# A change to a kernel

A Trainium2 kernel in raw Bass. Each change is traced through the code before it is run; then its result is given, and at the end why.

## The inputs

From the reference program:

~~~python
D_MODEL = 1024
BATCH = 1
SEQ = 256
DEPTH = 2
N_MIXERS = 2
N_CONV_LAYERS = (DEPTH + 1) // 2
N_MLA_LAYERS = DEPTH // 2
N_DENSE_LAYERS = (DEPTH + 1) // 2
N_MOE_LAYERS = DEPTH // 2
CONV_WIDTH = 3
N_HEADS = 8
QK_NOPE_DIM = 128
QK_ROPE_DIM = 64
QK_HEAD_DIM = QK_NOPE_DIM + QK_ROPE_DIM
V_HEAD_DIM = 128
Q_LORA_RANK = 384
KV_LORA_RANK = 256
ROPE_THETA = 10000.0
Q_BLOCK = 128
D_FF_DENSE = 2816
N_EXPERTS = 8
TOP_K = 2
D_FF_EXPERT = 2048
EPS = 1e-6
DEPTH_2 = 1
CHUNK = 64
MEM_LEN = 256
FOX_HEADS = 8
FOX_HEAD_DIM = 64
FOX_WIDTH = FOX_HEADS * FOX_HEAD_DIM
POOL_WIDTH = D_MODEL - FOX_WIDTH
POOL_WINDOWS = (2, 4, 8, 16)
POOL_GROUPS = len(POOL_WINDOWS)
POOL_GROUP_DIM = POOL_WIDTH // POOL_GROUPS
IN_COLS = 3 * FOX_WIDTH + POOL_WIDTH + FOX_HEADS
MEM_HEADS = 4
MEM_HEAD_DIM = 128
MEM_WIDTH = MEM_HEADS * MEM_HEAD_DIM
D_FF = ((-(-8 * D_MODEL // 3) + 255) // 256) * 256
_drawn_inputs = setup_inputs
def setup_inputs(seed=0):
    out = dict(first_inputs(seed))
    for name, value in second_inputs(seed + 1).items():
        if name != "x":
            out[name + "_2"] = value
    return out
def setup_inputs(seed=0):
    import zlib
    import numpy as np
    out = dict(_drawn_inputs(seed))
    spreads = {}
    factors = {'mla_q_a_norm': 8.0,
     'mla_kv_a_norm': 6.504,
     'mla_q_norm': 8.0,
     'mla_k_norm': 7.701,
     'g_q_fox_2': 6.218,
     'g_k_fox_2': 8.0,
     'g_mem_q_2': 8.0,
     'g_mem_kv_2': 8.0,
     'g_q_mem_2': 8.0,
     'g_k_mem_2': 8.0,
     'g_ffn_2': 8.0}
    for name, (base, spread) in spreads.items():
        noise = np.random.default_rng([zlib.crc32(name.encode()), seed]).standard_normal(out[name].shape)
        drawn = base * np.exp(spread * noise) if base else spread * noise
        out[name] = __import__('jax').numpy.asarray(drawn.astype(out[name].dtype))
    for name, factor in factors.items():
        out[name] = (out[name] * factor).astype(out[name].dtype)
    return out
~~~

## The kernel

This version passes the check below. Parts that the changes do not touch are left out, as marked.

~~~python
from contextlib import ExitStack
import concourse.bass as bass
import numpy as np
from concourse import mybir
P = 128
F32 = mybir.dt.float32
F32R = mybir.dt.float32r
I32 = mybir.dt.int32
ALU = mybir.AluOpType
ACT = mybir.ActivationFunctionType
AX = mybir.AxisListType
D = 1024
KD = D // P
T = 2
S = T * P
HALF = 512
# ... lines 17 to 19 left out
FF_GROUPS = [(i * HALF, min(HALF, FF - i * HALF)) for i in range(-(-FF // HALF))]
# ... lines 21 to 25 left out
HEADS, NOPE, ROPE = 8, 128, 64
QK = NOPE + ROPE
# ... lines 28 to 33 left out
QUARTERS = FE // HALF
EXPERT_CHUNKS = GU_CHUNKS + FE // (2 * P)
SLOT_ROWS = E * P
FOX_HEADS, FOX_DIM = 8, 64
FOX = FOX_HEADS * FOX_DIM
# ... lines 39 to 48 left out
UQ_GROUPS = HEADS // 2
NORM_BANKS = {p: (4, 5, 6, 7) for p in ("conv", "ffn1", "mla", "fox", "memkv", "mem")}
NORM_BANKS |= {p: (6, 7, 4, 5) for p in ("moe", "ffn2")}
OUT_BANKS = ((0, 2), (4, 5))
# ... lines 53 to 61 stand in the diff
    c[:, C_IDENT:C_IDENT + P] = row == col
    c[:, C_MASK:C_MASK + P] = np.where(col <= row, 0.0, NEG)
    c[:, C_BEFORE:C_BEFORE + P] = row < col
    c[:, C_UPTO:C_UPTO + P] = row <= col
    c[:, C_ONES:C_ONES + P] = 1.0
    c[:, C_IOTA:C_IOTA + P] = col
    c[:, C_FREQ:C_FREQ + ROPE // 2] = np.float32(10000.0) ** (
# ... lines 69 to 76 stand in the diff
        for t in range(T):
            then = t * P + np.arange(P)[:, None]
            inside = (then <= now) & (then > now - w)
            bands[:, g, t] = inside / np.minimum(now + 1, w) - (then == now)
    bands = np.concatenate([bands[:, :, 0], bands[:, :, 1, P:]], axis=2)
    return c, bands.reshape(P, -1)
GAINS = [
    ("norm_mix0", 8), ("norm_ffn0", 8), ("conv_w", 24), ("norm_mix1", 8), ("norm_ffn1", 8), ("q_a", 3), ("kv_a", 2),
    ("q_nope", 1), ("k_nope", 1), ("g_mix_2", 8), ("g_q_fox", 1), ("g_k_fox", 1), ("pool_scale", 4),
    ("g_mem_q", 8), ("g_mem_kv", 8), ("g_q_mem", 1), ("g_k_mem", 1), ("g_ffn_2", 8)]
GAIN_AT = {name: sum(n for _, n in GAINS[:i]) for i, (name, _) in enumerate(GAINS)}
N_GAINS = sum(n for _, n in GAINS)
def weight_stream(A):
# ... lines 90 to 94 left out
    def wide(name, w, k):
        return [(name, rows(w, k0, 2, 0, D), 2, D) for k0 in range(0, k, 2)]
# ... lines 97 to 102 left out
    for half in range(2):
        for part in (1, 2, 0):
            first += tall("conv_in", A["conv_w_in"][0], KD, part * D + half * HALF, HALF)
# ... lines 106 to 110 left out
    for q in range(2):
        first.append(("mla_ukv", rows(A["mla_w_ukv"][0], 0, KKV, q * D, D), KKV, D))
# ... lines 113 to 116 left out
    for q in range(4):
        last += tall("fox_in", A["w_in_2"][0], KD, q * HALF, HALF)
    for q in range(2):
        last += tall("mem_kv", A["w_mem_kv_2"][0], KD, q * HALF, HALF)
    last += wide("fox_out", A["w_out_2"][0], KD)
    last += tall("mem_q", A["w_mem_q_2"][0], KD, 0, HALF)
# ... lines 123 to 128 left out
def expert_chunk(A, e, c, down_by_half):
# ... lines 130 to 133 left out
    if down_by_half:
        half, q = by_half(j)
        v = w[bass.ds(e, 1), 4 * q * P:4 * (q + 1) * P, half * HALF:(half + 1) * HALF]
        return v.rearrange("e (p i) n -> p (e i) n", i=4), 4, HALF
    v = w[bass.ds(e, 1), 2 * j * P:2 * (j + 1) * P, :]
    return v.rearrange("e (p i) n -> p e (i n)", i=2), 1, 2 * D
def build(nc, A, out, upto=None):
    slots_in = nc.dram_tensor("moe_slots_in", (SLOT_ROWS + 2 * S, D), F32, kind="Internal").ap()
    slots_out = nc.dram_tensor("moe_slots_out", (E, P, D), F32, kind="Internal").ap()
# ... lines 143 to 150 left out
    with ExitStack() as ctx:
        sems = {}
        def sem(name):
            if name not in sems:
                sems[name] = ctx.enter_context(nc.semaphore(name))
            return sems[name]
# ... lines 157 to 161 left out
        x = sb("x", [P, T, D])
# ... lines 163 to 166 left out
        junk = sb("junk", [P, T, D], mybir.dt.bfloat16)
        const = sb("const", [P, C_END])
        gain = sb("gain", [P, N_GAINS])
# ... lines 170 to 177 left out
        forget_w = sb("forget_w", [P, KD, FOX_HEADS])
        forget_hi = sb("forget_hi", [P, KD, FOX_HEADS], F32R)
        forget_lo = sb("forget_lo", [P, KD, FOX_HEADS], F32R)
        forget_b = sb("forget_b", [P, FOX_HEADS])
# ... lines 182 to 188 left out
        ident = const[:, C_IDENT:C_IDENT + P]
        causal = sb("causal", [P, 2, P], mybir.dt.bfloat16)
        earlier = const[:, C_BEFORE:C_BEFORE + P]
        upto_now = const[:, C_UPTO:C_UPTO + P]
        ones = const[:, C_ONES:C_ONES + P]
        iota = const[:, C_IOTA:C_IOTA + P]
        M = {}
# ... lines 196 to 201 left out
        region(gain_rows=[P, P], conv_c=[P, T, HALF], conv_v=[P, T, HALF], conv_b=[P, T, HALF],
# ... lines 203 to 206 left out
        for p in ("ffn1", "ffn2"):
            region(**{p + "_silu": [P, T, HALF], p + "_act": [P, T, HALF],
# ... lines 209 to 217 left out
        region(moe_g=[P, D], h=[P, T, D],
               gT_hi=([P, KD, P], F32R), gT_lo=([P, KD, P], F32R), e_act=[P, QUARTERS, HALF],
               eT_hi=([P, FE // P, P], F32R), eT_lo=([P, FE // P, P], F32R), y=[P, D], rows_in=[P, D], back=[P, 2 * T - 1, D],
               pick=[P, T, P], put=[P, S], logitsT=[E, S], rt=[P, 20, T, E], rc=[P, 8, T],
               slot_of=[P, T, 2 * E], gate_of=[P, T, 2 * E], most=[P, 2],
               row_f=[P, 4, 2, T], row_to=([P, 2, T], I32), row_from=([P, 2, T], I32), mix=[P, 2, T],
               ahead_of=[P, T, E, E], least=[P, E, E])
        memory = dict(memT_hi=([P, KD, S], F32R), memT_lo=([P, KD, S], F32R), m_ss=[P, T], m_root=[P, T],
                      m_rinv=[P, T], mh_ss=[P, 2, T, MEM_HEADS], mh_root=[P, 2, T, MEM_HEADS],
# ... lines 227 to 233 stand in the diff
        region(mkv_=[P, T, 2 * MEM], **{name + "_": spec for name, spec in memory.items()},
               mkT=[P, MEM_HEADS, S], mq=[P, T, MEM], mqT=[P, MEM_HEADS, S], mem_tmp=[P, 5 * HALF])
        def scratch(v, width):
# ... lines 237 to 239 left out
        M["fox_p"], M["fox_pT"] = scratch(M["fox_tmp"], 3 * P)
        M["mem_p"], M["mem_pT"] = scratch(M["mem_tmp"], 4 * P)
        bank = [ctx.enter_context(nc.psum_tensor(f"bank{i}", [P, HALF], F32)) for i in range(8)]
# ... lines 243 to 275 left out
        def split_high(i, e, stream):
# ... lines 277 to 285 left out
            nc.scalar.activation(w_hi[:, slot, :n], raw_of(i, stream)[:, :n], ACT.Copy).then_inc(stream.high, 1)
# ... lines 287 to 293 left out
        heads = {"mla": HEADS, "fox": FOX_HEADS, "mem": MEM_HEADS}
# ... lines 295 to 320 left out
        def g(name, k=0):
            return gain[:, GAIN_AT[name] + k:GAIN_AT[name] + k + 1]
# ... lines 323 to 334 left out
        def _(sp):
            sp.dma_start(ident, A["shape_const"][:, :P]).then_inc(sem("loaded_ident"), 16)
# ... lines 337 to 340 left out
            for i, (_, view, k, n) in enumerate(first[:min(ENDS1, MOE0)]):
                load(i, W1, view, k, n)
                if i == 1:
                    sp.dma_start(const[:, P:], A["shape_const"][:, P:]).then_inc(sem("loaded_const"), 16)
            if "moe" in parts:
                def store_rows(e):
                    sp.wait_ge(sem("moe_y"), 1 + e)
# ... lines 348 to 380 left out
            for half in range(2):
                sp.wait_ge(sem("x_updated"), before(parts[-1], "x_updated") + 2 * half + 2)
                cols = slice(half * HALF, (half + 1) * HALF)
# ... lines 384 to 387 left out
        def _(pool):
# ... lines 389 to 393 left out
            at = GAIN_AT
# ... lines 395 to 399 left out
            def load_pair(name, src):
                for half in (0, 1):
                    pool.dma_start(rows[at[name]:at[name] + 1, half * FOX_DIM:(half + 1) * FOX_DIM],
# ... lines 403 to 413 left out
            load_pair("g_k_fox", A["g_k_fox_2"])
# ... lines 415 to 421 left out
            small(forget_w[:, :, :], A["w_in_2"][0][:, 3 * FOX + HALF:].rearrange("(k p) h -> p k h", p=P), "forget")
            small(forget_b[:, :], A["b_forget_2"][0:1, :].partition_broadcast(P), "forget")
            if "moe" in parts:
# ... lines 425 to 438 left out
                for choice in range(2):
                    for t in range(T):
                        pool.indirect_dma_start(
                            returned(choice, t), None, slots_out.rearrange("e p d -> (e p) d"),
                            bass.IndirectOffsetOnAxis(ap=M["row_from"][:, choice, t:t + 1], axis=0))\
# ... lines 444 to 455 stand in the diff
                small(M["bands"][:, :, :].rearrange("p g s -> p (g s)"), A["shape_bands"], "pool")
                small(M["w_pool"][:, :, :], A["w_pool_2"][0].rearrange("g c d -> c g d"), "pool")
        @block.scalar
        def _(act):
# ... lines 460 to 471 left out
            def norm(p, src, ready, gname, hi, ss, rt, between=None):
                table(ACT.Sqrt)
                for b in range(4):
                    act.wait_ge(sem("xT_turned"), before(p, "xT_turned") + b + 1)
                    for j in range(2):
                        k = 2 * b + j
                        ins = A_(hi[:, k, :], bank[NORM_BANKS[p][b]][:, j * S:(j + 1) * S], ACT.Copy, scale=g(gname, k))
# ... lines 479 to 483 left out
            def mean_square(p, src, ss, rt):
# ... lines 485 to 488 left out
                A_(rt[:, :], ss[:, :], ACT.Sqrt, bias=eps[:, :], scale=1.0 / D).then_inc(sem("root"), 1)
            def ffn(p, w):
# ... lines 491 to 494 left out
                def act_high(group):
                    nonlocal turned
                    for j in range(FF_GROUPS[group][1] // S):
                        act.wait_ge(sem("act_turned"), before(p, "act_turned") + turned + 1)
                        b = 4 + 2 * (group % 2) + j
                        A_(hi[:, 2 * turned:2 * turned + 2, :].rearrange("p k s -> p (k s)"), bank[b][:, :],
                           ACT.Copy).then_inc(sem("act_high"), 1)
                        turned += 1
                i = first_chunk
                for group, (_, n) in enumerate(FF_GROUPS):
# ... lines 505 to 509 left out
                    for t in range(T):
                        ins = A_(M[p + "_silu"][:, t, :n], bank[t][:, :n], ACT.Silu, scale=rinv[:, t:t + 1])
# ... lines 512 to 517 left out
            def attention(p, n_heads, blocks, scale, turn, value_part, filler=None, turned=0):
                st, p_, pT = M[p + "_st"], M[p + "_p"], M[p + "_pT"]
                width = blocks[-1][1]
                def exps(h):
# ... lines 522 to 524 left out
                    for t, (a, b) in enumerate(blocks):
                        ins = A_(p_[:, h % 2, a:b], bank[SCORE_BANKS[p][h % 2]][:, a:b], ACT.Exp,
                                 bias=st[:, h % 2, 1, t:t + 1], scale=scale(t, h), accum_out=st[:, h % 2, 2, t:t + 1])
                    ins.then_inc(sem("exps_done"), 1)
                def copy_turned(h):
# ... lines 530 to 532 left out
                    A_(pT[:, h % 2, :], bank[7][:, :width], ACT.Copy).then_inc(sem("pT"), 1)
                def value_high(h):
                    act.wait_ge(sem("values_in_psum"), before(p, "values_in_psum") + h + 1)
                    dst, src = value_part(h, xT_hi)
                    A_(dst, src, ACT.Copy).then_inc(sem("value_high"), 1)
# ... lines 538 to 546 left out
            A_(gain[:, :KD], bank[0][:, :KD], ACT.Copy).then_inc(sem("gains_ready"), 1)
# ... lines 548 to 551 left out
            A_(gain[:, KD:], bank[7][:, KD:N_GAINS], ACT.Copy).then_inc(sem("gains_ready"), 1)
# ... lines 553 to 557 left out
            A_(nsin[:, :, :], sin[:, :, :], ACT.Copy, scale=-1.0).then_inc(sem("rope_tables"), 1)
# ... lines 559 to 565 left out
            def conv_v_turned(half):
                for j in range(2):
                    act.wait_ge(sem("conv_v_turned"), 2 * half + j + 1)
                    k = 4 * half + 2 * j
                    A_(M["vT"][:, k:k + 2, 2:], bank[4 + j][:, :].rearrange("p (k s) -> p k s", k=2),
                       ACT.Copy).then_inc(sem("conv_vT"), 1)
# ... lines 572 to 589 left out
            if "mla" in parts:
# ... lines 591 to 594 left out
                def latents_high(b):
                    act.wait_ge(sem("mla_c_turned"), b + 1)
                    for at_, k in enumerate(LATENTS[b]):
                        gk = g("q_a", k) if k < KQ else g("kv_a", k - KQ)
                        ins = A_(M["cT_hi"][:, k, :], bank[4 + b][:, at_ * S:(at_ + 1) * S], ACT.Copy, scale=gk)
                    ins.then_inc(sem("mla_c_high"), 1)
                for j in range(2):
                    used(w1, i + 2 * j + 1)
                    for t in range(T):
                        ins = A_(dn[:, t, j * n:(j + 1) * n], bank[2 * j + t][:, :n], ACT.Copy,
                                 scale=rinv[:, t:t + 1])
# ... lines 606 to 615 left out
                A_(M["c_root"][:, 0:2], M["c_ss"][:, 0:2], ACT.Sqrt, bias=eps[:, :], scale=1.0 / Q_RANK)
                A_(M["c_root"][:, 2:4], M["c_ss"][:, 2:4], ACT.Sqrt, bias=eps[:, :], scale=1.0 / KV_RANK)\
# ... lines 618 to 633 left out
                for t in range(T):
                    ins = A_(M["qk_root"][:, t, HEADS:], M["qk_ss"][:, t, HEADS:], ACT.Sqrt, bias=M["k_bias"][:, t:t + 1],
                             scale=1.0 / QK)
                ins.then_inc(sem("mla_qk_root"), 1)
                w1.ahead(start_of["mla_uq"])
                def turn(h):
# ... lines 640 to 642 left out
                    A_(M["qkT"][:, h % 2, :S], bank[4][:, :S], ACT.Copy, scale=g("q_nope"))
                    A_(M["qkT"][:, h % 2, S:], bank[4][:, S:], ACT.Copy, scale=g("k_nope")).then_inc(sem("mla_qkT"), 1)
                in_junk = D // QK
                for pair in range(UQ_GROUPS):
                    act.wait_ge(W1.used, start_of["mla_uq"] + pair + 1)
                    for t in range(T):
                        ins = A_(q[:, t, pair * 2 * QK:(pair + 1) * 2 * QK], bank[2 * (pair % 2) + t][:, :2 * QK], ACT.Copy,
                                 scale=M["c_rinv"][:, t:t + 1])
# ... lines 651 to 654 left out
                    for h in (2 * pair, 2 * pair + 1):
                        for t in range(T):
                            at_ = HALF + ((h - in_junk) * T + t) * QK
# ... lines 658 to 662 left out
                A_(M["qk_root"][:, :, :HEADS], M["qk_ss"][:, :, :HEADS], ACT.Sqrt, bias=eps[:, :], scale=1.0 / QK)\
# ... lines 664 to 667 left out
                          lambda h, o: (o[:, h, :], bank[1][:, :S]), split_out, 1)
                w1.ahead(start_of["mla_out"] + 3)
            if "moe" in parts:
                h_, rt, rc = M["h"], M["rt"], M["rc"]
# ... lines 672 to 678 stand in the diff
                ins.then_inc(sem("moe_exp"), 1)
                def job_high(number, b, dst):
                    act.wait_ge(sem("moe_job"), number + 1)
                    A_(dst.rearrange("p k s -> p (k s)"), bank[b][:, :], ACT.Copy).then_inc(sem("moe_job_high"), 1)
# ... lines 683 to 690 left out
                def expert(e):
# ... lines 692 to 709 left out
                    for half in range(2):
                        ins = A_(M["y"][:, half * HALF:(half + 1) * HALF], bank[half][:, :], ACT.Copy)
                    ins.then_inc(sem("moe_y"), 1)
                def expert_put(e, n, number, job, last):
                    for c in range(EXPERT_CHUNKS):
# ... lines 715 to 721 left out
                        if c == 22:
# ... lines 723 to 727 left out
                            A_(M["y"][:, :HALF], bank[0][:, :], ACT.Copy).then_inc(sem("moe_y"), 1)
                    act.wait_ge(W1.used, MOE0 + EXPERT_CHUNKS + EXPERT_CHUNKS * e)
                    A_(M["y"][:, HALF:], bank[1][:, :], ACT.Copy).then_inc(sem("moe_y"), 1)
                for half in range(2):
                    act.wait_ge(sem("moe_job"), half + 1)
                    for k in range(4 * half, 4 * half + 4):
                        ins = A_(M["gT_hi"][:, k, :], bank[6 + half][:, k % 4 * P:(k % 4 + 1) * P], ACT.Copy,
                                 scale=g("norm_ffn1", k))
# ... lines 736 to 749 left out
            if "fox" in parts:
                act.wait_ge(W1.used, MOE0 + E * EXPERT_CHUNKS + over * (E * EXPERT_CHUNKS))
                w2.ahead(-AHEAD)
                z, cs = M["z"], M["cs"]
                norm("fox", x, x_ready["fox"], GAIN_OF["fox"], xT_hi, sumsq, root, lambda: w2.ahead(1 - AHEAD))
                act.wait_ge(sem("loaded_forget"), 32)
                A_(forget_hi[:, :, :], forget_w[:, :, :], ACT.Copy).then_inc(sem("forget_high"), 1)
                act.wait_ge(sem("rinv"), before("fox", "rinv") + 1)
                for j in range(2):
                    used(w2, 2 * j + 1)
                    for t in range(T):
                        ins = A_(z[:, t, j * HALF:(j + 1) * HALF], bank[2 * j + t][:, :], ACT.Copy,
                                 scale=rinv[:, t:t + 1])
# ... lines 763 to 766 left out
                for t in range(T):
                    A_(M["fox_tmp"][:, t * 2 * FOX:(t + 1) * 2 * FOX], z[:, t, :2 * FOX], ACT.Square)\
                        .then_inc(sem("fox_head_squares"), 1)
                act.wait_ge(sem("fox_sums"), T)
                A_(M["f_root"][:, :, :], M["f_ss"][:, :, :], ACT.Sqrt, bias=eps[:, :], scale=1.0 / FOX_DIM)\
                    .then_inc(sem("fox_qk_root"), 1)
                act.wait_ge(sem("forget_abs"), 1)
                A_(cs[:, 2, :, :], cs[:, 1, :, :], ACT.Exp).then_inc(sem("forget_exp"), 1)
                act.wait_ge(sem("forget_exp"), 1)
                A_(cs[:, 3, :, :], cs[:, 2, :, :], ACT.Ln, bias=ones[:, 0:1]).then_inc(sem("forget_ln"), 1)
                w2.ahead(start_of["mem_kv"] - 3)
# ... lines 778 to 790 stand in the diff
                    return o[rows_, h // 2, :], bank[0][rows_, :S]
                def beside(h):
                    if 1 <= h <= len(WINDOWS):
                        act.wait_ge(sem("pool_mapped"), h)
                        A_(xT_hi[:, KD // 2 + h - 1, :], bank[5][:, :S], ACT.Copy, scale=g("pool_scale", h - 1))\
                            .then_inc(sem("pool_high"), 1)
                    if h < len(WINDOWS):
# ... lines 798 to 800 left out
                        A_(M["mixed"][:, :], bank[4][:, :S], ACT.Copy).then_inc(sem("pool_mixed_copied"), 1)
                    if h in SPLIT_BESIDE:
                        w2.ahead(start_of["mem_kv"] + SPLIT_BESIDE.index(h))
                    if h == 5:
                        act.wait_ge(W2.used, start_of["mem_kv"] + 2)
                        for t in range(T):
                            ins = A_(M["mkv"][:, t, :MEM], bank[2 + t][:, :], ACT.Copy, scale=M["m_rinv"][:, t:t + 1])
                        ins.then_inc(sem("mem_k_done"), 1)
                attention("fox", FOX_HEADS, [(0, P), (P, 3 * P)], lambda t, h: FOX_DIM ** -0.5, lambda h: None, fox_value,
# ... lines 810 to 814 left out
                def memory_root(j):
                    act.wait_ge(sem("mem_sums"), j + 1)
                    A_(M["mh_root"][:, j, :, :], M["mh_ss"][:, j, :, :], ACT.Sqrt, bias=eps[:, :], scale=1.0 / MEM_DIM)\
                        .then_inc(sem("mem_qk_root"), 1)
                def turned_pairs(dst, gname, signal, name):
                    for k in range(MEM_HEADS // 2):
                        act.wait_ge(sem(signal), k + 1)
                        A_(dst[:, 2 * k:2 * k + 2, :], bank[4 + k][:, :].rearrange("p (h s) -> p h s", h=2), ACT.Copy,
                           scale=g(gname)).then_inc(sem(name), 1)
                act.wait_ge(sem("mem_k_done"), 1)
                act.wait_ge(sem("value_low"), before("fox", "value_low") + FOX_HEADS)
# ... lines 826 to 830 left out
            if "mem" in parts:
# ... lines 832 to 835 left out
                for t in range(T):
                    ins = A_(mq[:, t, :], bank[t][:, :], ACT.Copy, scale=rinv[:, t:t + 1])
# ... lines 838 to 849 left out
        def _(dve):
# ... lines 851 to 878 left out
            def residual(p, w, last_chunk, halves_apart=False):
                w.ahead(last_chunk + 1 - AHEAD if halves_apart else last_chunk)
                for half in range(2):
# ... lines 882 to 885 left out
                    for t in range(T):
                        xs = x[:, t, half * HALF:(half + 1) * HALF]
# ... lines 888 to 1015 left out
            if "mla" in parts:
# ... lines 1017 to 1063 left out
                def rotate_queries(pair):
                    dve.wait_ge(sem("mla_q_done"), pair + 1)
                    heads_ = slice(2 * pair, 2 * pair + 2)
# ... lines 1067 to 1090 left out
                def turn(h):
# ... lines 1092 to 1097 left out
                    for half in range(2):
                        rows_ = slice(ROPE * half, ROPE * (half + 1))
# ... lines 1100 to 1114 left out
            if "moe" in parts:
# ... lines 1116 to 1161 left out
                def rows_of_choices():
                    per_expert = iota[:, :E].unsqueeze(1).broadcast_to([P, T, E])
                    row, to, here, from_ = (M["row_f"][:, j, :, :] for j in range(4))
# ... lines 1165 to 1320 left out
            if "fox" in parts:
                z, cs = M["z"], M["cs"]
                w2.ahead(-AHEAD)
                norm("fox", lambda: w2.ahead(1 - AHEAD))
                dve.wait_ge(sem("forget_high"), 1)
                V.tensor_tensor(forget_lo[:, :, :], forget_w[:, :, :], forget_hi[:, :, :].bitcast(F32), ALU.subtract)\
                    .then_inc(sem("forget_low"), 1)
                w2.ahead(1)
# ... lines 1329 to 1335 stand in the diff
                    dve.wait_ge(sem("fox_head_squares"), t + 1)
                    V.tensor_reduce(M["f_ss"][:, t, :],
                                    M["fox_tmp"][:, t * 2 * FOX:(t + 1) * 2 * FOX].rearrange("p (h d) -> p h d", h=2 * FOX_HEADS),
                                    AX.X, ALU.add).then_inc(sem("fox_sums"), 1)
                dve.wait_ge(sem("forget_logits"), 1)
                for t in range(T):
                    ins = V.scalar_tensor_tensor(cs[:, 0, t, :], bank[7][:, S + t * FOX_HEADS:S + (t + 1) * FOX_HEADS],
                                                 rinv[:, t:t + 1], forget_b[:, :], ALU.mult, ALU.add)
                link(ins)
                link(V.tensor_scalar(cs[:, 4, :, :], cs[:, 0, :, :], -1.0, None, ALU.mult))
                V.tensor_tensor(cs[:, 1, :, :], cs[:, 0, :, :], cs[:, 4, :, :], ALU.min).then_inc(sem("forget_abs"), 1)
                inverse("fox_qk_root", "fox_qk_rinv", 1, M["f_rinv"][:, :, :], M["f_root"][:, :, :])
                for t in range(T):
                    zh = z[:, t, :2 * FOX].rearrange("p (h d) -> p h d", h=2 * FOX_HEADS)
                    ins = V.tensor_tensor(zh, zh, per_feature(M["f_rinv"][:, t, :], FOX_DIM), ALU.mult)
                    ins.then_inc(sem("fox_heads_ready"), 1)
                dve.wait_ge(sem("forget_ln"), 1)
                V.scalar_tensor_tensor(cs[:, 5, :, :], cs[:, 0, :, :], 0.0, cs[:, 3, :, :], ALU.min, ALU.subtract)\
                    .then_inc(sem("forget_log"), 1)
                def fox_group(j):
                    used(w2, 2 * j + 1)
                    for t in range(T):
                        ins = V.tensor_scalar(z[:, t, j * HALF:(j + 1) * HALF], bank[2 * (j % 2) + t][:, :],
                                              rinv[:, t:t + 1], None, ALU.mult)
                    ins.then_inc(sem("fox_vp_done"), 1)
# ... lines 1361 to 1369 stand in the diff
                        dve.wait_ge(sem("pool_high"), h)
                        V.scalar_tensor_tensor(xT_lo[:, KD // 2 + h - 1, :], bank[5][:, :S], g("pool_scale", h - 1),
                                               xT_hi[:, KD // 2 + h - 1, :].bitcast(F32), ALU.mult, ALU.subtract)\
                            .then_inc(sem("pool_low"), 1)
                    if h in SPLIT_BESIDE:
                        w2.ahead(start_of["mem_kv"] + SPLIT_BESIDE.index(h))
                def opposite(h, to, best):
                    return V.tensor_scalar(to, best, -(FOX_DIM ** -0.5), None, ALU.mult)
                def fox_value(h, o):
                    rows_ = slice(FOX_DIM * (h % 2), FOX_DIM * (h % 2 + 1))
                    return o[rows_, h // 2, :], bank[0][rows_, :S]
                attention("fox", FOX_HEADS, [(0, P), (P, 3 * P)], opposite, lambda h: None, fox_value, beside)
# ... lines 1382 to 1399 left out
            if "mem" in parts:
# ... lines 1401 to 1407 left out
                def opposite(h, to, best):
                    return V.tensor_tensor(to, best, M["mq_scale"][:, 1, :, h], ALU.mult)
# ... lines 1410 to 1415 left out
        def _(pe):
            mm, turn_ = nc.tensor.matmul, nc.tensor.transpose
# ... lines 1418 to 1421 left out
            def three(dst, a_hi, a_lo, b_hi, b_lo, start, stop):
                mm(dst, a_hi, b_hi, start=start, stop=False)
                mm(dst, a_hi, b_lo, start=False, stop=False)
                return mm(dst, a_lo, b_hi, start=False, stop=stop)
            def tall(w, i, e, xh, xl, k0, kn, n, banks, start, stop, tokens=T, turned_for=None):
                wh, wl = weights(w, i, e)
                for k in range(kn):
                    if turned_for and k % 2 == 0:
                        pe.wait_ge(sem("xT_low"), before(turned_for, "xT_low") + (k0 + k) // 2 + 1)
                    for t in range(tokens):
                        tok = slice(t * P, (t + 1) * P)
# ... lines 1433 to 1436 left out
            def wide(w, i, e, xh, xl, k0, banks, start, stop, tokens=T, halves_signal=None):
                wh, wl = weights(w, i, e)
                for half in range(2):
                    for k in range(2):
                        for t in range(tokens):
                            tok = slice(t * P, (t + 1) * P)
                            cols = slice(k * D + half * HALF, k * D + (half + 1) * HALF)
# ... lines 1444 to 1461 left out
            def out_half(w, i, k0, half, start, stop):
                wh, wl = weights(w, i, 0)
                for k in range(2):
                    for t in range(T):
                        tok = slice(t * P, (t + 1) * P)
# ... lines 1467 to 1551 left out
            turn_(bank[0][:, :KD], M["gain_rows"][:KD, :], ident[:KD, :KD]).then_inc(sem("gains_turned"), 1)
# ... lines 1553 to 1588 left out
            if "mla" in parts:
# ... lines 1590 to 1656 left out
                def value(h):
# ... lines 1658 to 1663 left out
                    mm(b[:, P:S], v[:, 1, :], pT[:, S:], start=False, stop=True).then_inc(sem("values_in_psum"), 1)
# ... lines 1665 to 1668 left out
            if "moe" in parts:
# ... lines 1670 to 1684 left out
                mm(bank[1][:, E:2 * E], earlier, chosen[:, 1, :], start=False, stop=True).then_inc(sem("moe_placed"), 1)
# ... lines 1686 to 1731 left out
                def expert(e, first):
                    number = first_job(e, TURNED_JOBS)
                    pe.wait_ge(sem("moe_drained"), number - 1 if first else number)
                    for k in range(KD):
# ... lines 1736 to 1738 left out
                        for quarter in (2, 3, 0, 1):
                            if k == 0 and quarter == 0 and not first:
                                pe.wait_ge(sem("moe_y"), 1 + e)
# ... lines 1742 to 1759 left out
                def expert_put(e, n, number, job, last):
                    pe.wait_ge(sem("moe_y"), E + 2 * n)
# ... lines 1762 to 1773 left out
                    for c in range(FE // 256):
# ... lines 1775 to 1777 left out
                        tall(W1, MOE0 + GU_CHUNKS + c, e, eth, etl, 4 * q, 4, HALF, (half,), q == 0, q == 3, tokens=1)
                        if c in (0, 1):
                            turn_act(e, 2 + c, 4)
                        if c == 6:
                            pe.wait_ge(sem("moe_y"), E + 2 * n + 1)
                            for t in range(T):
                                scatter(0, t)
                def scatter_right(n):
                    pe.wait_ge(sem("moe_y"), E + 2 * n + 2)
# ... lines 1787 to 1791 left out
                mm(bank[4][:, :E], ones, chosen[:, 0, :], start=True, stop=False)
                mm(bank[4][:, :E], ones, chosen[:, 1, :], start=False, stop=True).then_inc(sem("moe_counted"), 1)
# ... lines 1794 to 1813 left out
            if "fox" in parts:
                z, cs = M["z"], M["cs"]
                norm("fox", x, x_ready["fox"])
                free = [None, None, ("fox_qk_done", 1), ("fox_qk_done", 2)]
                def fox_group(j, between=None):
                    if free[j]:
                        pe.wait_ge(sem(free[j][0]), free[j][1])
                    group(W2, 2 * j, xT_hi, xT_lo, HALF, (2 * (j % 2), 2 * (j % 2) + 1), "fox" if j == 0 else None,
# ... lines 1822 to 1824 left out
                def forget_product():
                    pe.wait_ge(sem("xT_low"), before("memkv", "xT_low") + 4)
                    pe.wait_ge(sem("forget_low"), 1)
                    for k in range(KD):
                        ins = three(bank[7][:FOX_HEADS, :S], forget_hi[:, k, :], forget_lo[:, k, :], xT_hi[:, k, :],
# ... lines 1830 to 1832 left out
                pe.wait_ge(sem("forget_cT"), 1)
                for t in range(T):
                    ins = turn_(bank[7][:, S + t * FOX_HEADS:S + (t + 1) * FOX_HEADS], M["cT"][:FOX_HEADS, t * P:(t + 1) * P],
                                ident[:FOX_HEADS, :FOX_HEADS])
# ... lines 1837 to 1839 left out
                def turn_pairs(pairs):
                    for k in pairs:
                        if k >= 2:
                            pe.wait_ge(sem("fox_qkT"), k - 1)
                        for j in range(2):
                            for t in range(T):
                                c0 = j * FOX + k * P
                                ins = turn_(bank[4 + k % 2][:, (j * T + t) * P:(j * T + t + 1) * P], z[:, t, c0:c0 + P],
                                            ident)
# ... lines 1849 to 1852 left out
                ls = cs[:, 5, :, :]
                mm(b[:, 0:FOX_HEADS], upto_now, ls[:, 0, :], start=True, stop=True)
                mm(b[:, FOX_HEADS:2 * FOX_HEADS], ones, ls[:, 0, :], start=True, stop=False)
                mm(b[:, FOX_HEADS:2 * FOX_HEADS], upto_now, ls[:, 1, :], start=False, stop=True)\
                    .then_inc(sem("forget_sum"), 1)
# ... lines 1858 to 1868 stand in the diff
                    if quarter == 0:
                        pe.wait_ge(sem("fox_vp_done"), 2)
                    if quarter == 4:
                        pe.wait_ge(sem("pool_low"), len(WINDOWS))
                    for k in (2 * half, 2 * half + 1):
                        row = 4 * (c % 2) + k
                        for t in range(T):
                            tok = slice(t * P, (t + 1) * P)
                            ins = three(bank[2 + 2 * for_v + t][:, :], M["memT_hi"][:, row, tok], M["memT_lo"][:, row, tok],
                                        wh[:, k * HALF:(k + 1) * HALF], wl[:, k * HALF:(k + 1) * HALF],
                                        row == 0, row == KD - 1)
                    if half:
                        ins.then_inc(W2.used, 1)
                def beside(h):
                    if h == 0:
                        pe.wait_ge(sem("fox_vp_done"), 2)
                        pe.wait_ge(sem("loaded_pool"), 32)
                        pe.wait_ge(sem("fox_qkT"), FOX_HEADS // 2)
                    if h < len(WINDOWS):
                        if h:
                            pe.wait_ge(sem("pool_mixed_copied"), h)
                        zp = z[:, :, 3 * FOX + h * P:3 * FOX + (h + 1) * P]
                        mm(bank[4][:, :S], zp[:, 0, :], M["bands"][:, h, :S], start=True, stop=False)
                        mm(bank[4][:, P:S], zp[:, 1, :], M["bands"][:, h, S:], start=False, stop=True)\
                            .then_inc(sem("pool_mixed"), 1)
                    if 1 <= h <= len(WINDOWS):
# ... lines 1895 to 1897 left out
                        mm(bank[5][:, :S], M["w_pool"][:, h - 1, :], M["mixed"][:, :], start=True, stop=True)\
                            .then_inc(sem("pool_mapped"), 1)
                    if h not in (0, 4):
                        memory_product(h if h < 4 else h - 1)
                def early_product(h):
                    if h == 2:
# ... lines 1904 to 1914 stand in the diff
                    if h:
                        pe.wait_ge(sem("value_low"), before("fox", "value_low") + h)
                    v = z[:, :, 2 * FOX + h // 2 * P:2 * FOX + (h // 2 + 1) * P]
                    b, pT = bank[0], M["fox_pT"][:, h % 2, :]
                    mm(b[:, :S], v[:, 0, :], pT[:, :S], start=True, stop=False)
                    mm(b[:, P:S], v[:, 1, :], pT[:, S:], start=False, stop=True).then_inc(sem("values_in_psum"), 1)
                attention("fox", FOX_HEADS, CAUSAL, early_product, score, value, beside)
                def turn_memory(src, name):
                    for k in range(MEM_HEADS // 2):
                        for h in range(2):
                            for t in range(T):
                                ins = turn_(bank[4 + k][:, (h * T + t) * P:(h * T + t + 1) * P],
                                            src[:, t, (2 * k + h) * P:(2 * k + h + 1) * P], ident)
                        ins.then_inc(sem(name), 1)
                def before_out(c):
                    pe.wait_ge(sem("value_low"), before("fox", "value_low") + FOX_HEADS)
# ... lines 1931 to 1935 left out
            if "mem" in parts:
# ... lines 1937 to 1939 left out
                group(W2, start_of["mem_q"], xT_hi, xT_lo, HALF, (0, 1), "mem")
                pe.wait_ge(sem("mem_q_done"), 1)
                turn_memory(mq, "mem_queries_turned")
                def score_m(h, to):
                    pe.wait_ge(sem("mem_qT"), h // 2 + 1)
                    for t in range(T):
                        ins = mm(to[:, t * S:(t + 1) * S], M["mqT"][:, h, t * P:(t + 1) * P], M["mkT"][:, h, :],
                                 start=True, stop=True)
                    ins.then_inc(sem("scores_in_psum"), 1)
                def value_m(h):
# ... lines 1950 to 1952 left out
                    for m in range(T):
                        ins = mm(bank[1][:, :S], mkv[:, m, MEM + h * P:MEM + (h + 1) * P], pT[:, m * S:(m + 1) * S],
# ... lines 1955 to 1962 left out
def layout(inputs):
    const, bands = shape_constants()
    arrays = {n: np.ascontiguousarray(a) for n, a in inputs.items()}
    return arrays | {"shape_const": const, "shape_bands": bands, "shape_blank": np.zeros((P, D), np.float32)}
def kernel(**inputs):
# ... lines 1968 to 1973 left out
    out = nc.dram_tensor("out_0", (1, S, D), F32, kind="ExternalOutput").ap()
    build(nc, A, out)
    return run_bass_kernel_spmd(nc, [arrays], core_ids=[0]).results[0]["out_0"]
~~~

## The check

Each version is built for the chip and then run in the instruction-level simulator with its race detector on. The run must end, and the outputs must be finite and agree with the reference within bounds. A version can fail by a data race, a semaphore race, a deadlock, NaN or inf, wrong values, a read of memory that it has not written, or a refusal by the build. The simulator fills memory that was never written with NaN and refuses most reads of bytes that still belong to an earlier tile.

## Change 1, to the kernel above

~~~diff
--- before.py
+++ after.py
@@ -53,9 +53,8 @@
 SCORE_BANKS = {"mla": (6, 3), "fox": (6, 1), "mem": (6, 3)}
 MLA_TMP = 5 * 3 * P
 SPLIT_BESIDE = (0, 2, 4)
-C_IDENT, C_MASK, C_BEFORE, C_UPTO, C_ONES, C_IOTA, C_FREQ, C_TIE, C_ASIDE, C_SEL = np.cumsum(
+C_IDENT, C_MASK, C_BEFORE, C_UPTO, C_ONES, C_IOTA, C_FREQ, C_TIE, C_ASIDE, C_END = np.cumsum(
     [0, P, P, P, P, P, P, ROPE // 2, E, 2 * T]).tolist()
-C_END = C_SEL + FOX_HEADS * P
 def shape_constants():
     c = np.zeros((P, C_END), np.float32)
     row, col = np.arange(P)[:, None], np.arange(P)[None, :]
@@ -69,8 +68,6 @@
         -np.arange(0, ROPE, 2, dtype=np.float32) / np.float32(ROPE))
     c[:, C_TIE:C_TIE + E] = E - np.arange(E)
     c[:, C_ASIDE:C_ASIDE + 2 * T] = SLOT_ROWS + row + P * np.arange(2 * T)[None, :]
-    for h in range(FOX_HEADS):
-        c[h, C_SEL + h * P:C_SEL + (h + 1) * P] = -(FOX_DIM ** 0.5)
     bands = np.zeros((P, len(WINDOWS), T, S), np.float32)
     now = np.arange(S)[None, :]
     for g, w in enumerate(WINDOWS):
@@ -227,7 +224,7 @@
                       mh_rinv=[P, 2, T, MEM_HEADS], mem_st=[P, 2, 4, 2], mq_scale=[P, 2, T, MEM_HEADS])
         region(mem=[P, T, D])
         region(mkv=[P, T, 2 * MEM], **memory,
-               z=[P, T, 3 * FOX + HALF], fqT=[P, FOX_HEADS, S], fkT=[P, FOX_HEADS // 2, S],
+               z=[P, T, 3 * FOX + HALF], fqT=[P, FOX_HEADS, S], fkT=[P, FOX_HEADS, S],
                mixed=[P, S], cs=[P, 6, T, FOX_HEADS], cT=[P, S],
                f_ss=[P, T, 2 * FOX_HEADS], f_root=[P, T, 2 * FOX_HEADS], f_rinv=[P, T, 2 * FOX_HEADS],
                fox_st=[P, 2, 4, 2], fox_tmp=[P, CHUNK], bands=[P, len(WINDOWS), S + P], w_pool=[P, len(WINDOWS), P])
@@ -444,12 +441,11 @@
                             .then_inc(sem("moe_returned"), 16)
             if "fox" in parts:
                 pool.wait_ge(sem("x_updated"), before("moe", "x_updated") + 4)
-                by_pair = M["fqT"].rearrange("p (k j) s -> p k j s", j=2)
-                for half in range(2):
-                    nc.gpsimd.memset(by_pair[FOX_DIM * (1 - half):FOX_DIM * (2 - half), :, half, :], 0.0)\
-                        .then_inc(sem("fox_cleared"), 1)
-                pool.wait_ge(sem("fox_cleared"), 2)
-                nc.gpsimd.memset(M["cT"][:, :], 0.0).then_inc(sem("fox_cleared"), 1)
+                for name, value in (("fqT", -(FOX_DIM ** 0.5)), ("fkT", 0.0)):
+                    by_pair = M[name].rearrange("p (k j) s -> p k j s", j=2)
+                    for half in range(2):
+                        nc.gpsimd.memset(by_pair[FOX_DIM * (1 - half):FOX_DIM * (2 - half), :, half, :], value)\
+                            .then_inc(sem("fox_cleared"), 1)
                 pool.wait_ge(W2.high, 2)
                 small(M["mem"][:, :, :], A["mem_2"][0].rearrange("(t p) d -> p t d", p=P), "mem")
                 pool.wait_ge(W2.high, 4)
@@ -672,7 +668,8 @@
                 act.wait_ge(sem("loaded_router"), 16)
                 A_(router_hi[:, :, :], router[:, :, :], ACT.Copy).then_inc(sem("router_high"), 1)
                 norm("moe", x, x_ready["moe"], GAIN_OF["moe"], xT_hi, sumsq, root)
-                A_(M["y"][:, :], const[:, :D], ACT.Copy, scale=0.0).then_inc(sem("moe_y"), 1)
+                A_(M["y"].rearrange("p (h n) -> p h n", h=2), const[:, :HALF].unsqueeze(1).broadcast_to([P, 2, HALF]), ACT.Copy,
+                   scale=0.0).then_inc(sem("moe_y"), 1)
                 act.wait_ge(sem("moe_logits_ready"), 1)
                 for t in range(T):
                     ins = A_(rt[:, 1, t, :], rt[:, 0, t, :], ACT.Exp, bias=rc[:, 0, t:t + 1])
@@ -778,13 +775,16 @@
                 for k in range(FOX_HEADS // 2):
                     act.wait_ge(sem("fox_pair_turned"), k + 1)
                     if k == 0:
-                        act.wait_ge(sem("fox_cleared"), 3)
+                        act.wait_ge(sem("fox_cleared"), 4)
                     for half in range(2):
                         rows_ = slice(FOX_DIM * half, FOX_DIM * (half + 1))
                         A_(M["fqT"][rows_, 2 * k + half, :], bank[4 + k % 2][rows_, :S], ACT.Copy,
                            scale=gain[rows_, GAIN_AT["g_q_fox"]:GAIN_AT["g_q_fox"] + 1])
-                    A_(M["fkT"][:, k, :], bank[4 + k % 2][:, S:], ACT.Copy, scale=g("g_k_fox"))\
-                        .then_inc(sem("fox_qkT"), 1)
+                    for half in range(2):
+                        rows_ = slice(FOX_DIM * half, FOX_DIM * (half + 1))
+                        ins = A_(M["fkT"][rows_, 2 * k + half, :], bank[4 + k % 2][rows_, S:], ACT.Copy,
+                                 scale=gain[rows_, GAIN_AT["g_k_fox"]:GAIN_AT["g_k_fox"] + 1])
+                    ins.then_inc(sem("fox_qkT"), 1)
                 w2.ahead(start_of["mem_kv"] - 1)
                 def fox_value(h, o):
                     rows_ = slice(FOX_DIM * (h % 2), FOX_DIM * (h % 2 + 1))
@@ -1329,7 +1329,6 @@
                 norm_low("memkv", "g_mem_kv", M["memT_lo"], M["memT_hi"])
                 inverse("root", "rinv", before("memkv", "rinv") + 1, M["m_rinv"][:, :], M["m_root"][:, :])
                 dve.wait_ge(sem("forget_product"), 1)
-                dve.wait_ge(sem("fox_cleared"), 3)
                 V.tensor_copy(M["cT"][:FOX_HEADS, :], bank[7][:FOX_HEADS, :S]).then_inc(sem("forget_cT"), 1)
                 w2.ahead(3)
                 for t in range(T):
@@ -1361,9 +1360,20 @@
                 fox_group(2)
                 dve.wait_ge(sem("forget_sum"), 1)
                 summed = bank[7][:, :T * FOX_HEADS].rearrange("p (t h) -> p t h", t=T)
-                V.tensor_copy(cs[:, 0, :, :], summed).then_inc(sem("forget_sum_copied"), 1)
-                dve.wait_ge(sem("forget_sum_turned"), 1)
-                V.tensor_copy(M["cT"][:FOX_HEADS, :], bank[7][:FOX_HEADS, :S]).then_inc(sem("forget_cT"), 1)
+                by_pair = M["fox_tmp"][:, :T * HALF].rearrange("p (t k j d) -> p t k j d", t=T, k=FOX_HEADS // 2, j=2)
+                for half in range(2):
+                    ins = V.tensor_copy(by_pair[:, :, :, 1 - half, 0],
+                                        summed.rearrange("p t (k j) -> p t k j", j=2)[:, :, :, half])
+                ins.then_inc(sem("forget_sum_copied"), 1)
+                dve.wait_ge(sem("fox_cleared"), 4)
+                for two in range(2):
+                    dve.wait_ge(sem("forget_sum_turned"), two + 1)
+                    for half in range(2):
+                        row = FOX_DIM * (1 - half)
+                        heads_ = M["fkT"][row:row + 1, 4 * two:4 * two + 4, :].rearrange("p (k j) s -> p k j s", j=2)
+                        V.tensor_copy(heads_[:, :, half, :],
+                                      bank[6 + two][row:row + 1, :].rearrange("p (k s) -> p k s", k=2))\
+                            .then_inc(sem("forget_cT"), 1)
                 fox_group(3)
                 def beside(h):
                     if 1 <= h <= len(WINDOWS):
@@ -1858,11 +1868,14 @@
                 def forget_and_pairs():
                     turn_pairs((2, 3))
                     pe.wait_ge(sem("forget_sum_copied"), 1)
-                    for t in range(T):
-                        ins = turn_(b[:FOX_HEADS, t * P:(t + 1) * P], cs[:, 0, t, :], ident)
-                    ins.then_inc(sem("forget_sum_turned"), 1)
+                    sums = M["fox_tmp"][:, :T * HALF].rearrange("p (t k d) -> p t k d", t=T, k=FOX_HEADS // 2)
+                    for two in range(2):
+                        for k in range(2):
+                            for t in range(T):
+                                ins = turn_(bank[6 + two][:, (k * T + t) * P:(k * T + t + 1) * P],
+                                            sums[:, t, 2 * two + k, :], ident)
+                        ins.then_inc(sem("forget_sum_turned"), 1)
                 fox_group(3, forget_and_pairs)
-                pe.wait_ge(sem("forget_cT"), 2)
                 def memory_product(quarter):
                     c, half, for_v = quarter // 2, quarter % 2, quarter // 4
                     wh, wl = weights(W2, start_of["mem_kv"] + c, 0)
@@ -1904,11 +1917,10 @@
                         memory_product(0)
                 def score(h, to):
                     pe.wait_ge(sem("fox_qkT"), h // 2 + 1)
-                    qT, kT = M["fqT"][:, h, :], M["fkT"][:, h // 2, :]
-                    sel = const[:, C_SEL + h * P:C_SEL + (h + 1) * P]
+                    pe.wait_ge(sem("forget_cT"), 2 + 2 * (h // 4) + h % 2)
+                    qT, kT = M["fqT"][:, h, :], M["fkT"][:, h, :]
                     for t, (a, keys) in enumerate(((0, P), (P, S))):
                         mm(to[:, a:a + keys], qT[:, t * P:(t + 1) * P], kT[:, :keys], start=True, stop=False)
-                        mm(to[:, a:a + keys], sel, M["cT"][:, :keys], start=False, stop=False)
                         ins = mm(to[:, a + keys - P:a + keys], causal[:, 0, :], causal[:, 1, :], start=False, stop=True)
                     ins.then_inc(sem("scores_in_psum"), 1)
                 def value(h):
~~~

### Trace

1. Hunks in order.
   - Constants: `C_SEL` and its rows go, so `C_END` = 6·128+32+8+4 = 812.
   - `fkT` grows from [P,4,S] to [P,8,S].
   - Pool: four memsets (`fqT` to -8, `fkT` to 0), each raising `fox_cleared`; the `cT` memset goes.
   - `y` is zeroed through a broadcast of `const[:, :HALF]`.
   - ACT waits `fox_cleared` 4 and writes `fkT` per head.
   - DVE drops its `fox_cleared` 3 wait before the first `cT` copy.
   - DVE puts the sums into `fox_tmp`, then copies single rows of banks 6 and 7 into `fkT`, raising `forget_cT` four times.
   - PE turns `fox_tmp` into banks 6 and 7, and loses its `forget_cT` 2 wait after group 3.
   - `score` waits `forget_cT` per head and loses the `sel` matmul.

2. Constants and space. The old width was 812+1024 columns, so `const` shrinks by 4096 bytes per partition; `fkT` grows by 4·256·4 = 4096. Old `const[:, :D]` would overrun 812, but the new read stops at 512, and [P,1,512] broadcast to [P,2,512] matches `y` viewed as (h n). No printed reader of `C_SEL` remains. Bounds hold.

3. Does the algebra survive? Head h of parity j has data in rows 64j..64j+63. In the other half `fqT` is -8 throughout, and `fkT` is 0 except row 64(1-j), which gets the cumulative sum. The contraction gives q·k - 8·c, the same term that `sel` (-8 over 8 rows, each head selecting one) added. Values agree.

4. Is the turned layout right? `fox_tmp[:, :1024]` is viewed as t=2, k=4, j=2, d=64. Head 2k+half goes to column 64(1-half) of its pair's 128. Turning pair 2·two+k puts it in row 64(1-half) of bank 6+two, columns (2k+t)·128.
   - two=0, half=0: row 64 goes to heads 0 and 2.
   - two=0, half=1: row 0 goes to heads 1 and 3.
   - two=1, half=1: row 0 of bank 7 goes to heads 5 and 7.

   Each copy is [1,2,256] on both sides, at start partition 0 or 64. The shapes and heads match.

5. Are the other turned columns written? ACT wrote squares at `t * 2 * FOX:(t + 1) * 2 * FOX`, columns 0..2047. DVE waits `fox_head_squares` 1 and 2 before reducing them and later raises `forget_sum_copied`, which PE waits for. All 1024 columns are defined, and the reductions come before the overwriting copies: they raise `fox_sums`, ACT waits for it before raising `fox_qk_root`, and DVE waits for that before the copies. `fox_p` and `fox_pT` share this storage, but the first exps follow `scores_in_psum`, which PE raises after the turns. Closed.

6. Clears. Pool raises `fox_cleared` to 4; ACT waits 4 at k=0 and DVE waits 4 before its row copies. ACT's rows of a head and DVE's row lie in opposite halves, so those writes are disjoint. The removed `cT` memset is not missed: the remaining reader takes `M["cT"][:FOX_HEADS, ...]`, which DVE has written. That copy follows `forget_product`, behind the whole fox norm. No uninitialised row appears.

7. Banks 6 and 7 before the turns. `norm` for memkv used bank 6; `forget_product` on PE waits `before("memkv", "xT_low") + 4`, so DVE has finished it. Bank 7's sums are read before `forget_sum_copied`. Entry is ordered.

8. `forget_cT` counts: the first `cT` copy makes 1; (two, half) = (0,0), (0,1), (1,0), (1,1) make 2, 3, 4, 5. `score` waits 2+2·(h//4)+h%2: h=0 gives 2, h=1 gives 3, h=2 gives 2, h=3 gives 3, h=4 gives 4, h=7 gives 5. For the contents of `fkT` each wait is exactly the right copy.

9. Do those waits also protect the bank? `SCORE_BANKS` for fox is (6, 1), so `score(0, to)` writes bank 6, columns 0..127 and 128..383, on all 128 partitions. It waits `fox_qkT` 1 and `forget_cT` 2. Value 2 is the half=0 copy, `bank[6][64:65]`. The half=1 copy reads `bank[6][0:1, :]`, columns 0..511, and raises 3. So PE may start overwriting bank 6 while DVE has not read row 0.

10. Could something else order it?
    - `forget_sum_turned` runs from PE to DVE only.
    - The old `pe.wait_ge(sem("forget_cT"), 2)` is gone; no line after `fox_group(3, forget_and_pairs)` replaces it.
    - `fox_vp_done` 2 would order it, since DVE raises it in `fox_group(3)` after the copies, but it is waited for in `beside(0)` and `memory_product(0)`, the latter from `early_product` at h=2. `early_product(0)` waits for nothing printed.
    - Weights of group 3 need DVE's low parts. `residual` treats `last_chunk + 1 - AHEAD` differently from `last_chunk`, so AHEAD appears to exceed 1 and chunk 7 would be split by `used(w2, 5)` in `fox_group(2)`, before the copies.

    PE's attention body is left out; if it ran `beside(0)` before `score(0)` this would close, though nothing printed says so. On the printed lines the edge is absent.

11. Consequence: the Trainium skill's PSUM page says TensorE writing and VectorE reading one bank and quadrant at once is a collision with wrong data. Partition 0 of bank 6 is such a place. In time, PE may still have group 3 products after the turns, which could let DVE finish first; that delay is not a semaphore edge.

12. Bank 7 at the end: the probabilities of head 0 are turned into bank 7 only after its exps, which need DVE's `opposite` result, issued after all four copies. Bank 1 for head 1 is not touched by the row copies. These two close.

13. Forecast: values, space and initialisation hold. The fault met first is the PE write of `score(0)` into bank 6 against DVE's half=1 read there, ordered by a count one too low. The left-out attention order is the doubt. A data race is the likelier result.

Verdict before the run: it fails with a data race (chance of passing: 36 in 100).

### Result

The version failed with a data race.

~~~text
PsumBankConflict: PSUM bank conflict (core 0): PE WRITE(bank6) and the earlier DVE READ(bank6) both use PSUM bank 6, partitions 0-31, and nothing orders them: the earlier instruction is DVE instruction #705 and engine PE is only synchronized with DVE instructions through #704.
Prior Instruction I-3575 : DVE TensorCopy out=[dt.float32@fkT_set+256:[[2048, 1], [512, 2], [1, 256]]] in=[dt.float32@bank6_set:[[512, 1], [1, 512]]]  update:S[forget_cT]++1
Current Instruction I-8000 :  PE Matmult wait:S[forget_cT]>=2 out=[dt.float32@bank6_set:[[512, 128], [1, 128]]] in=[dt.float32@fkT_set:[[2048, 128], [1, 128]], dt.float32@fqT_set:[[2048, 128], [1, 128]]] start_tensor_calc=True stop_tensor_calc=False tile_size=(128, 128) tile_position=(0, 0) 
~~~

## Trying a fix

Step 9 found this: DVE #705 is the `half=1` read of bank 6, row 0, and PE I-8000 is `score(0)`, whose `forget_cT` wait of 2 covers only #704. The wait must count both copies out of each bank: 3 for heads 0–3, 5 for heads 4–7.

~~~diff
--- before.py
+++ after.py
@@ -1918,5 +1918,5 @@
                 def score(h, to):
                     pe.wait_ge(sem("fox_qkT"), h // 2 + 1)
-                    pe.wait_ge(sem("forget_cT"), 2 + 2 * (h // 4) + h % 2)
+                    pe.wait_ge(sem("forget_cT"), 3 + 2 * (h // 4))
                     qT, kT = M["fqT"][:, h, :], M["fkT"][:, h, :]
                     for t, (a, keys) in enumerate(((0, P), (P, S))):
~~~

Count 3 comes from the last DVE read of bank 6, so `score(0)` follows both. Count 5 is the total, and all four copies need only turns and clears issued before any score, so no cycle arises. No storage moves. Bank 7 should stay ordered through the first head's maximum, which DVE computes after the copies. The remaining doubt is a fault later in attention, hidden by this stop, or in the left-out lines. Chance of passing: 87 in 100.

The patched version passed the check.

The pass confirms that count 3 orders both bank 6 row copies before `score(0)`; the patched version was not run on a chip. It cures the fault and keeps the change. "The wait must count both copies out of each bank" is false for bank 7: fox scores are written to banks 6 and 1 only, and count 4 covers the rows of heads 4 and 6, so their 5 is extra order. "need only turns and clears" is false: DVE also passes `fox_group(2)` and `forget_sum`.

## Why change 1 failed

A wait that covers the data an instruction reads need not cover the readers of the bank that it overwrites. Before the change, PE's wait for `forget_cT` 2 after `fox_group(3, forget_and_pairs)` covered the last copy of the sums, and those sums were turned in bank 7, not in the bank of the first score. The rule is the message's, and the Trainium skill's PSUM page gives it for the chip. Whether the two accesses overlap in time on a chip is not run.

The trace in hindsight. Steps 9 and 10 decided it, and both hold on recount. Step 10 had to leave open the order inside PE's attention and a guess at `AHEAD`; the message shows that neither supplied an edge. Step 11's remark that group 3 products might let DVE finish first remains a guess about time. The patched version's pass, in the simulator, agrees with steps 2 to 8 on values, space and initialisation. No second fault was named.

To carry over. When a wait is narrowed to the one copy whose result an instruction reads, check also that every copy out of the PSUM bank and quadrants which that instruction overwrites is ordered before it, by the count or by another edge.
